# A change to a kernel

A Trainium2 kernel in raw Bass. Each change is traced through the code before it is run; then its result is given, and at the end why.

## The inputs

From the reference program:

~~~python
D_MODEL = 1024
BATCH = 1
SEQ = 1024
DEPTH = 1
DEC_BATCH = 8
DEC_SEQ = 8
PAST_LEN = 512
PAGE_SIZE = 128
DIFF_HEADS = 8
DIFF_HEAD_DIM = 64
DIFF_V_DIM = 2 * DIFF_HEAD_DIM
ROT_DIM = DIFF_HEAD_DIM // 4
ROPE_THETA = 500000.0
Q_BLOCK = 128
RET_HEADS = 4
RET_KEY_DIM = 256
RET_VALUE_DIM = 512
RET_THETA = 10000.0
RET_CHUNK = 128
FFN_HIDDEN = ((8 * D_MODEL // 3 + 255) // 256) * 256
NORM_EPS = 1e-5
NEG_INF = -1e30
DIFF_QK_W = DIFF_HEADS * 2 * DIFF_HEAD_DIM
DIFF_V_W = DIFF_HEADS * DIFF_V_DIM
RET_QK_W = RET_HEADS * RET_KEY_DIM
RET_V_W = RET_HEADS * RET_VALUE_DIM
IN_WIDTHS = (DIFF_QK_W, DIFF_QK_W, DIFF_V_W, RET_QK_W, RET_QK_W, RET_V_W, RET_V_W, D_MODEL, D_MODEL)
IN_W = sum(IN_WIDTHS)
kernel_name = "hybrid_diffattn_retention_decode_step"
F32 = jnp.float32
_drawn_inputs = setup_inputs
def setup_inputs(seed: int = 0) -> dict:
    key = jax.random.key(seed)
    ks = jax.random.split(key, 24)
    n_pages = PAST_LEN // PAGE_SIZE
    n_used = DEC_BATCH * n_pages
    n_phys = n_used + n_used // 4
    page_table = jax.random.permutation(ks[0], n_phys)[:n_used].reshape(DEC_BATCH, n_pages).astype(jnp.int32)
    def nrm(k, shape, scale):
        return scale * jax.random.normal(k, shape, F32)
    return {
        "x_prompt": nrm(ks[1], (BATCH, SEQ, D_MODEL), 1.0),
        "x_sample": nrm(ks[2], (DEC_BATCH, DEC_SEQ, D_MODEL), 1.0),
        "cache_k": nrm(ks[3], (DEPTH, n_phys, PAGE_SIZE, DIFF_HEADS, 2, DIFF_HEAD_DIM), 1.0),
        "cache_v": nrm(ks[4], (DEPTH, n_phys, PAGE_SIZE, DIFF_HEADS, DIFF_V_DIM), 1.0),
        "state_ret": nrm(ks[5], (DEPTH, DEC_BATCH, RET_HEADS, RET_KEY_DIM, RET_VALUE_DIM), 0.5),
        "page_table": page_table,
        "norm_mix_g": 1.0 + nrm(ks[6], (DEPTH, D_MODEL), 0.02),
        "w_in": nrm(ks[7], (DEPTH, D_MODEL, IN_W), D_MODEL ** -0.5),
        "b_gate": nrm(ks[8], (DEPTH, 2 * D_MODEL), 0.02),
        "lambda_q1": nrm(ks[9], (DEPTH, DIFF_HEAD_DIM), 0.1),
        "lambda_k1": nrm(ks[10], (DEPTH, DIFF_HEAD_DIM), 0.1),
        "lambda_q2": nrm(ks[11], (DEPTH, DIFF_HEAD_DIM), 0.1),
        "lambda_k2": nrm(ks[12], (DEPTH, DIFF_HEAD_DIM), 0.1),
        "subln_g": 1.0 + nrm(ks[13], (DEPTH, DIFF_V_DIM), 0.02),
        "w_pa": nrm(ks[14], (DEPTH, DIFF_V_W, D_MODEL), DIFF_V_W ** -0.5),
        "w_pb": nrm(ks[15], (DEPTH, RET_V_W, D_MODEL), RET_V_W ** -0.5),
        "w_o": nrm(ks[16], (DEPTH, D_MODEL, D_MODEL), D_MODEL ** -0.5),
        "norm_ffn_g": 1.0 + nrm(ks[17], (DEPTH, D_MODEL), 0.02),
        "w_gu": nrm(ks[18], (DEPTH, D_MODEL, 2 * FFN_HIDDEN), D_MODEL ** -0.5),
        "w_down": nrm(ks[19], (DEPTH, FFN_HIDDEN, D_MODEL), FFN_HIDDEN ** -0.5),
        "norm_final_g": 1.0 + nrm(ks[20], (D_MODEL,), 0.02),
    }
def setup_inputs(seed=0):
    import zlib
    import numpy as np
    out = dict(_drawn_inputs(seed))
    spreads = {}
    factors = {'b_gate': 8.0,
     'lambda_q1': 8.0,
     'lambda_k1': 8.0,
     'subln_g': 6.538,
     'norm_ffn_g': 4.284,
     'norm_final_g': 2.957}
    for name, (base, spread) in spreads.items():
        noise = np.random.default_rng([zlib.crc32(name.encode()), seed]).standard_normal(out[name].shape)
        drawn = base * np.exp(spread * noise) if base else spread * noise
        out[name] = __import__('jax').numpy.asarray(drawn.astype(out[name].dtype))
    for name, factor in factors.items():
        out[name] = (out[name] * factor).astype(out[name].dtype)
    return out
~~~

## The kernel

This version passes the check below. Parts that the changes do not touch are left out, as marked.

~~~python
import math
from contextlib import ExitStack
import numpy as np
import concourse.bass as bass
from concourse import mybir
F = mybir.dt.float32
R = mybir.dt.float32r
I32 = mybir.dt.int32
BF = mybir.dt.bfloat16
ALU = mybir.AluOpType
ACT = mybir.ActivationFunctionType
AX = mybir.AxisListType
D = 1024
TP = 1024
DB, DS = 8, 8
TS = DB * DS
T = TP + TS
NT = TP // 128 + 1
SAMPLE = NT - 1
KD = D // 128
PAST, PAGE = 512, 128
NPG = PAST // PAGE
N_PHYS = 40
DH, DHD, DV = 8, 64, 128
RH, RK, RV = 4, 256, 512
# ... lines 26 to 28 left out
NEG = -1e30
EPS = 1e-5
LAM_INIT = 0.8 - 0.6 * math.exp(-0.3 * 0)
WN = 512
# ... lines 33 to 38 left out
QA, KA, VA, QR, KR, VR = 0, 1024, 2048, 3072, 4096, 5120
PW = N_TM * WN
# ... lines 41 to 50 left out
HT, HC = T // 2, T // 4
# ... lines 52 to 80 left out
        self.i, self.per, self.at = i, per, self.n
# ... lines 82 to 92 left out
def hybrid_layer(nc, x_prompt, x_sample, cache_k, cache_v, state_ret, page_table, norm_mix_g, w_in, b_gate,
# ... lines 94 to 100 left out
    proj = nc.dram_tensor("proj", [T, PW], F).ap()
# ... lines 102 to 132 left out
    def activations(n, st):
        return (sb(f"xt_h{n}", [128, KD, T], R, st), sb(f"xt_l{n}", [128, KD, T], R, st),
                sb(f"xs_hl{n}", [128, KD, 128], R, st), sb(f"acc{n}", [128, NT * D], F, st))
    st = ExitStack()
    xt_h1, xt_l1, xs_hl1, acc1 = activations(1, st)
# ... lines 138 to 141 left out
    x_rows = acc1[:, :].rearrange("p (t d) -> p t d", d=D)
    h_rows = acc2[:, :].rearrange("p (t d) -> p t d", d=D)
    m_t = acc2[:, 0:KD * T].rearrange("p (k n) -> p k n", n=T)
    psum = ctx.enter_context(nc.psum_tensor("psum", [128, 8, 512], F))
# ... lines 146 to 163 left out
    roped = sem("roped")
    stored = [sem(f"stored{s}") for s in range(3)]
# ... lines 166 to 183 left out
    def load_half(sp, src, h, nk=KD):
# ... lines 185 to 197 left out
    def load_w_in(sp, i, w):
        col = i * (2 * WN) + w * WN
        src = w_in[0].rearrange("(k p) n -> p k n", p=128)[:, :, bass.ds(col, WN)]
# ... lines 201 to 279 left out
    def dve_rstd(dve, tag, t):
# ... lines 281 to 283 left out
        nc.vector.tensor_scalar(v, v, 1.0 / D, EPS, ALU.mult, ALU.add).then_inc(s["variance"], 1)
# ... lines 285 to 289 left out
        dstep.done(nc.vector.tensor_scalar(z, z, -0.5, 1.5, ALU.mult, ALU.add))
# ... lines 291 to 294 left out
    def scaled_rows(tag, t):
        p = rows(t)
        return x_rows[0:p, t, :] if tag == "mix" else edge[0:p, t % 2 * D:(t % 2 + 1) * D]
    def dve_scale_tile(dve, tag, src, t, place=None):
# ... lines 299 to 301 left out
        nc.vector.scalar_tensor_tensor(scaled_rows(tag, t), src[0:p, t, :], rstd[0:p, t:t + 1], gain[0:p, 0:D], ALU.mult,
# ... lines 303 to 323 left out
    def dve_low_tile(dve, tag, t, place, xh, xl, xs):
        for b in range(2):
            g = place(b)
            dve.wait_ge(norm_sems[tag]["high"], 2 * t + b + 1)
            ks = slice(4 * b, 4 * b + 4)
# ... lines 329 to 333 left out
    def pe_token_tile(pe, xh, xl, xs, s, split, g, nk=KD, ready=None, ahead=None, behind=None):
        for t in range(NT):
# ... lines 336 to 339 left out
            for k in range(nk):
# ... lines 341 to 345 left out
                at = slice(t * 128, t * 128 + 128)
                if t == SAMPLE:
                    passes = ((xs[:, k, :], w_h), (xs[:, k, :], w_l))
                else:
                    passes = ((xh[:, k, at], w_h), (xl[:, k, at], w_h), (xh[:, k, at], w_l))
                for n, (x, w) in enumerate(passes):
# ... lines 352 to 356 left out
    def pe_feature_tile(pe, xh, xl, s, split, g, order=range(4), free=None, ready=None, beside=None):
        for j, m in enumerate(order):
# ... lines 359 to 362 left out
            for k in range(KD):
                if beside is not None:
                    beside(j, k)
# ... lines 366 to 369 left out
                for n, (w, x) in enumerate(((w_h, xh), (w_h, xl), (w_l, xh))):
                    for c, (a, width) in enumerate(CHUNKS):
# ... lines 372 to 378 left out
    def sp_load_gain(sp, g):
        sp.dma_start(gain[:, 0:D], g.partition_broadcast(128)).then_inc(gain_loaded, 16)
# ... lines 381 to 385 left out
    def sp_project(sp):
# ... lines 387 to 401 left out
        for s in range(3):
            sp.sem_inc(stored[s], 16)
        sp.wait_ge(mix_full, 2 * NT)
        sp.wait_ge(const_loaded, 32)
        sp.dma_start(pages, page_table.rearrange("(o b) n -> o (b n)", o=1)).then_inc(const_loaded, 16)
        sp.wait_ge(const_loaded, 48)
        sp_att_constants(sp)
        def store(i, j, t, n_roped, n_raw):
            u = NT * j + t
            if n_roped is not None:
                sp.wait_ge(roped, n_roped)
            if n_raw is not None:
                sp.wait_ge(raw_ready, n_raw)
            col = i * (2 * WN) + j * WN
            sp.dma_start(proj[t * 128:t * 128 + rows(t), bass.ds(col, WN)],
                         edge[0:rows(t), u % 3 * WN:(u % 3 + 1) * WN]).then_inc(stored[u % 3], 16)
        def tiles(first, n, rotate, roped_before):
            with sp.Fori(first, first + n) as i:
                for j in range(2):
                    for t in range(NT):
                        if rotate:
                            store(i, j, t, (i - first) * (2 * NT) + (roped_before + NT * j + t + 1), None)
                        elif t == SAMPLE:
                            store(i, j, t, (i - first) * 2 + (roped_before + j + 1), None)
                        else:
                            store(i, j, t, None, i * (2 * NT) + (NT * j + t + 1))
# ... lines 428 to 433 stand in the diff
        for s in range(3):
            sp.wait_ge(stored[s], 16 * (1 + N_TM * NT // 3))
        sp_gates(sp)
    VR_I = 5
    G_TM = 0
    def pe_project(pe):
        pe.wait_ge(ident_loaded, 16)
        pe_norm_tile(pe, "mix", 0, lambda b: b)
# ... lines 442 to 456 left out
    def act_project(act):
# ... lines 458 to 466 left out
        with act.Fori(0, W_KR // 2) as i:
            for u in range(2 * NT):
                t, g = u % NT, G_TM + u
                act.wait_ge(bank_full, i * (2 * NT) + (g + 1))
                act.wait_ge(stored[u % 3], i * (16 * 6) + 16 * (u // 3 + 1))
# ... lines 472 to 482 left out
        act.wait_ge(roped, 8 * NT + 6)
        act_gates(act)
    dstep = Count(dve_step)
    def dve_project(dve):
# ... lines 487 to 496 left out
        def combine(i, u, n_half):
            p = edge[0:TS, u % 3 * WN:(u % 3 + 1) * WN]
            dve.wait_ge(half_ready, n_half)
            return nc.vector.tensor_tensor(p, p, edge[0:TS, 2560:3072], ALU.add)
        def rotate_diff(u):
# ... lines 502 to 511 left out
            nc.vector.tensor_tensor(slot[:, :, 0:16], by_cos, by_sin, ALU.add).then_inc(roped, 1)
        def rotations(first, n, rotate, roped_before):
            with dve.Fori(first, first + n) as i:
                dstep.loop(i - first, 2 * NT + 2)
                for u in range(2 * NT):
                    dve.wait_ge(raw_ready, i * (2 * NT) + (u + 1))
                    dve.wait_ge(roped, (i - first) * (2 * NT) + (roped_before + u))
# ... lines 519 to 523 left out
        def copies(first, n):
            with dve.Fori(first, first + n) as i:
                for j in range(2):
                    combine(i, NT * j + SAMPLE, i * 2 + (j + 1)).then_inc(roped, 1)
# ... lines 528 to 533 left out
        dve.wait_ge(roped, 8 * NT + 6)
        dve.wait_ge(a_ready, 2 * DH)
        dve_gates(dve)
    NQ = TP // 128
    STEPS = DH * NQ
    HALF = TP // 2
# ... lines 540 to 543 left out
    def att_view(width):
        x = acc1[:, att_at[0]:att_at[0] + width]
        att_at[0] += width
        assert att_at[0] <= NT * D
        return x
    prob = att_view(2 * TP).rearrange("p (c n) -> p c n", c=2)
    mix = att_view(TP)
    mix_t = att_view(TP)
# ... lines 552 to 565 left out
    lam_step = sem("lam_step")
    mask_ready = sem("mask_ready")
# ... lines 568 to 611 left out
    def sp_att_constants(sp):
        sp.dma_start(causal, c_causal).then_inc(att_const, 16)
        for n, v in enumerate((lambda_q1, lambda_q2, lambda_k1, lambda_k2)):
# ... lines 615 to 617 left out
    def att_rows(half, col):
        h, c = divmod(half, 2)
        return proj[c * HALF:(c + 1) * HALF, col + h * 128:col + (h + 1) * 128].rearrange("(b p) d -> p b d", p=128)
    def sp_load_qk(sp, m):
# ... lines 622 to 624 left out
        sp.dma_start(qk_in[m % 2], att_rows(half, {"K": KA, "Q": QA}[kind])).then_inc(qk_loaded[m % 2], 16)
# ... lines 626 to 629 left out
    def sp_vr_attention(sp):
        def store_unit(u):
            i, j, t = VR_I + u // (2 * NT), u // NT, u % NT
            if t == SAMPLE:
                sp.wait_ge(roped, 8 * NT + 2 + j + 1)
            else:
                sp.wait_ge(raw_ready, G_VR + u + 1)
            sp.dma_start(proj[t * 128:t * 128 + rows(t), VR + j * WN:VR + (j + 1) * WN],
                         edge[0:rows(t), u % 3 * WN:(u % 3 + 1) * WN]).then_inc(stored[u % 3], 16)
# ... lines 639 to 642 left out
        def copy_rows(n):
            t = n // 2
            dst, dst_new, col = ((k_prompt[0, 0].rearrange("t h c d -> t (h c d)"),
                                  k_sample[0].rearrange("b t h c d -> (b t) (h c d)"), KA),
# ... lines 647 to 649 left out
            sp.dma_start(out, proj[t * 128:t * 128 + rows(t), col:col + D]).then_inc(copied, 16)
# ... lines 651 to 655 left out
        for n in range(STEPS):
# ... lines 657 to 672 left out
            if n == 3:
                sp.wait_ge(s_norm, 5)
                sp.dma_start(a_t.rearrange("(h e) n -> e h n", e=DV)[:, :, TP:T], o_square).then_inc(s_a_stored, 16)
# ... lines 676 to 686 left out
    def pe_vr_attention(pe):
# ... lines 688 to 704 left out
        def scores(n):
# ... lines 706 to 711 left out
            for a in range(0, (qb + 1) * 128, 512):
                width = min(512, (qb + 1) * 128 - a)
                for c in range(2):
                    r = slice(c * DHD, (c + 1) * DHD)
# ... lines 716 to 743 left out
        pe.wait_ge(s_out_read, DB)
# ... lines 745 to 751 left out
        pe.wait_ge(mask_ready, 2)
# ... lines 753 to 766 left out
    def act_vr_attention(act):
# ... lines 768 to 775 left out
        def keys(x):
# ... lines 777 to 789 left out
        keys(("K", 0))
# ... lines 791 to 794 left out
        for n in range(STEPS):
# ... lines 796 to 812 left out
            if n in X_AT and X_AT[n][0] == "K":
                keys(X_AT[n])
        for u in UNITS_OF[STEPS]:
            act_token_unit(act, W_VR, u)
    def act_att_constants(act):
        act.wait_ge(att_const, 96)
        nc.scalar.copy(causal_b, causal).then_inc(mask_ready, 1)
        nc.scalar.copy(ident_b, ident[:, :]).then_inc(mask_ready, 1)
        act.wait_ge(lam_step, 1)
        nc.scalar.activation(lam_exp[:, :], lam_sum[:, :], ACT.Exp).then_inc(lam_step, 1)
    def dve_att_constants(dve):
# ... lines 824 to 826 left out
        nc.vector.tensor_reduce(lam_sum[:, :], lam_prod, AX.X, ALU.add).then_inc(lam_step, 1)
    def dve_lambda(dve):
        dve.wait_ge(lam_step, 2)
        dstep.done(nc.vector.tensor_tensor(neg_lam[:, :], lam_exp[:, 1:2], lam_exp[:, 0:1], ALU.subtract))
        dstep.wait(dve)
        dstep.done(nc.vector.tensor_scalar(neg_lam[:, :], neg_lam[:, :], -LAM_INIT, None, ALU.add))
        dstep.done(nc.vector.tensor_scalar(sub_gain[:, :], sub_gain[:, :], 1.0 - LAM_INIT, None, ALU.mult))
        dstep.wait(dve)
    def dve_vr_attention(dve):
# ... lines 836 to 841 left out
        def weights(n):
# ... lines 843 to 852 left out
            nc.vector.scalar_tensor_tensor(mix[:, 0:width], prob[:, 1, 0:width], coef[:, :], prob[:, 0, 0:width],
                                           ALU.mult, ALU.add).then_inc(mix_ready, 1)
# ... lines 855 to 865 left out
        def norm_begin(half):
            v, y, z = o_var[:, :], o_rstd[:, :], o_newton[:, :]
            dve.wait_ge(out_read, 4 * half + 4)
            dstep.done(nc.vector.tensor_scalar(v, o_square_sum[half % 2][:, :], 1.0 / DV, EPS, ALU.mult, ALU.add))
# ... lines 870 to 872 left out
            dstep.done(nc.vector.tensor_scalar(y.bitcast(I32), o_seed[:, :], -1.0, float(0x5f3759df), ALU.mult, ALU.add))
            dstep.wait(dve)
            newton_step(v, y, z, -3.0)
        def newton_step(v, y, z, c):
# ... lines 877 to 880 left out
            dstep.done(nc.vector.scalar_tensor_tensor(y, z, c, y, ALU.add, ALU.mult))
# ... lines 882 to 888 left out
        def combine_unit(u):
            p = edge[0:TS, u % 3 * WN:(u % 3 + 1) * WN]
            dve.wait_ge(half_ready, 2 * VR_I + u // NT + 1)
            nc.vector.tensor_tensor(p, p, edge[0:TS, 2560:3072], ALU.add).then_inc(roped, 1)
# ... lines 893 to 917 left out
        norm_end(2 * DH - 1)
        for n in (STEPS - 1, STEPS):
            for u in UNITS_OF[n]:
                if u % NT == SAMPLE:
                    combine_unit(u)
        outputs(X_LAST)
    W_KR, W_VR = 6, 10
    G_KR = NT * W_KR
# ... lines 926 to 933 stand in the diff
    k_new_t = acc1[:, 5120:5632].rearrange("p (h t) -> p h t", h=DH)
    s_prob = acc1[:, 5632:5632 + PAST + DS]
    q_wide = acc1[:, 6152:6440]
    s_comb = acc1[:, 6440:6504]
    comb = acc1[:, 6504:6578]
    s_mix_t = acc1[:, 6656:6976].rearrange("p (b n) -> p b n", n=TS)
    pages = acc1[0:1, 6976:6976 + DB * NPG].bitcast(I32)
    o_rows = acc1[:, 7168:7424]
    o_new = acc1[:, 7680:8192].rearrange("p (h t) -> p h t", h=DH)
    page_t = [acc1[:, 8192 + 512 * s:8192 + 512 * (s + 1)] for s in range(2)]
    v_own = gain[0:DS, 0:D]
    rope_flat = rope_diff[:, :, :, :].rearrange("p t s d -> p (t s d)")
    rope_cos = [acc1[:, 7424 + 128 * s:7424 + 128 * (s + 1)] for s in range(2)]
    rope_sin = [rope_flat[:, 128 * s:128 * (s + 1)] for s in range(2)]
    new_loaded = sem("new_loaded")
    vo_loaded = sem("vo_loaded")
    rope_loaded = [sem("rope_loaded0"), sem("rope_loaded1")]
    pg_loaded = [sem(f"pg_loaded{s}") for s in range(4)]
    new_full = sem("new_full")
# ... lines 953 to 963 left out
    s_out_full = sem("s_out_full")
# ... lines 965 to 971 left out
    class Beside:
        def __init__(self, steps):
            self.steps = steps
            self.at = next(steps, None)
        def to(self, kg):
            while self.at is not None and self.at < kg:
                self.at = next(self.steps, None)
    def pe_token_groups(pe, w0):
        for u in range(VR_UNITS):
# ... lines 981 to 983 left out
            for k in range(KD):
                if t == 0 and k % 4 == 0:
                    pe.wait_ge(w_split, 2 * w + k // 4 + 1)
                at, s = slice(t * 128, t * 128 + 128), w % 2
                if t == SAMPLE:
                    passes = ((xs_hl1[:, k, :], w_h), (xs_hl1[:, k, :], w_l))
                else:
                    passes = ((xt_h1[:, k, at], w_h), (xt_l1[:, k, at], w_h), (xt_h1[:, k, at], w_l))
                for n, (x, wt) in enumerate(passes):
# ... lines 993 to 997 left out
    def act_token_unit(act, w0, u):
        t, g = u % NT, NT * w0 + u
        act.wait_ge(bank_full, g + 1)
        act.wait_ge(stored[u % 3], 16 * (g // 3 + 1))
        nc.scalar.copy(edge[0:rows(t), u % 3 * WN:(u % 3 + 1) * WN],
                       psum[0:rows(t), VB + u % 2, :]).then_inc(raw_ready, 1)
        act.wait_ge(raw_ready, g + 1)
        if t == SAMPLE:
            act.wait_ge(roped, 4 * NT + 2 + u // NT * NT if w0 == W_KR else 8 * NT + 2 + u // NT)
# ... lines 1007 to 1030 stand in the diff
            for u in range(VR_UNITS):
# ... lines 1032 to 1068 stand in the diff
        sp_load_v(sp, 0)
        beside.to(math.inf)
        sp.wait_ge(s_out_t_full, DB)
        sp_load_v(sp, 1)
    def pe_kr_decode(pe):
        groups = pe_token_groups(pe, W_KR)
        def project(n):
            for _ in range(n):
                next(groups)
        def page(s, p):
            pe.wait_ge(pg_loaded[p], 16 * (2 * s + 1))
            for e in range(2):
                pe.wait_ge(page_ready, max(8 * s + 2 * p + e - 1, 0))
                for h in range(4):
                    last = nc.tensor.transpose(psum[:, PT_ + e, h * 128:(h + 1) * 128],
                                               ring[p][:, (4 * e + h) * 128:(4 * e + h + 1) * 128], ident[:, :])
# ... lines 1085 to 1104 left out
        def weights(s):
            pe.wait_ge(s_comb_ready, s + 1)
            pe.wait_ge(s_mix_ready, s)
            for b in range(NPG + 1):
                m = 128 if b < NPG else DS
# ... lines 1110 to 1112 left out
        def outputs(s):
            pe.wait_ge(s_mix_ready, s + 1)
            pe.wait_ge(s_out_read, s)
            pe.wait_ge(vo_loaded, 16 * (s + 1))
            for p in range(NPG + 1):
                if p < NPG:
                    pe.wait_ge(pg_loaded[p], 16 * (2 * s + 2))
                for j in range(4):
                    out, cols = psum[32 * j:32 * j + 16, BQ, 0:256], slice(256 * j, 256 * j + 256)
                    if p < NPG:
                        last = nc.tensor.matmul(out, s_mix_t[:, p, 16 * j:16 * j + 16], ring[p][:, cols],
                                                start=p == 0, stop=False)
# ... lines 1125 to 1131 stand in the diff
                last = nc.tensor.transpose(psum[:, BQ, e * 128:(e + 1) * 128], o_rows[:, e * 128:(e + 1) * 128], ident[:, :])
            last.then_inc(s_out_t_full, 1)
        project(4)
        pe.wait_ge(bank_free, RING + G_KR)
        pe.wait_ge(new_loaded, 48)
        for b, x in enumerate((k_new, q_new)):
            for h in range(DH):
                last = nc.tensor.transpose(psum[:, b, h * TS:(h + 1) * TS], x[:, h * 128:(h + 1) * 128], ident[0:TS, 0:TS])
            last.then_inc(new_full, 1)
# ... lines 1141 to 1143 left out
        for s in range(DB):
            for p in range(NPG):
# ... lines 1146 to 1149 left out
            scores(s, NPG - 1)
# ... lines 1151 to 1158 left out
    def act_kr_decode(act):
# ... lines 1160 to 1168 left out
        act.wait_ge(new_full, 1)
        nc.scalar.copy(k_new_t, psum[:, 0, :].rearrange("p (h t) -> p h t", h=DH)).then_inc(new_t_ready[0], 1)
        beside = Beside(unit_steps())
        for s in range(DB):
            at = dec_kg(s)
            for p in range(NPG):
                beside.to(at + 5 * p)
                page(s, p)
            beside.to(at + 22)
            act.wait_ge(s_max, s + 1)
            act.wait_ge(s_mix_full, s)
            nc.scalar.activation(s_prob, psum[:, ST:ST + 2, :].rearrange("p b n -> p (b n)")[:, 0:PAST + DS],
# ... lines 1181 to 1191 stand in the diff
    def dve_kr_decode(dve):
        def rotate(u):
            p, t = rows(u % NT), u % NT
            flat = edge[0:p, u % 3 * WN:(u % 3 + 1) * WN]
            pair = flat.rearrange("p (h j c) -> p h j c", c=2, j=RK // 2)
            by_cos = edge[0:p, 1536:2048].rearrange("p (h j c) -> p h j c", c=2, j=RK // 2)
            by_sin = edge[0:p, 2048:2560].rearrange("p (h j c) -> p h j c", c=2, j=RK // 2)
            cos = rope_cos[u % 2][0:p].unsqueeze(1).to_broadcast([p, 2, RK // 2])
            sin = rope_sin[u % 2][0:p].unsqueeze(1).to_broadcast([p, 2, RK // 2])
            dve.wait_ge(raw_ready, G_KR + u + 1)
            dve.wait_ge(rope_loaded[u % 2], 32 * (u // 2 + 1))
            dve.wait_ge(roped, 4 * NT + 2 + u)
            if t == SAMPLE:
                own = edge[0:TS, u % 3 * WN:(u % 3 + 1) * WN]
                dve.wait_ge(half_ready, W_KR + u // NT + 1)
                dstep.done(nc.vector.tensor_tensor(own, own, edge[0:TS, 2560:3072], ALU.add))
# ... lines 1208 to 1214 left out
            nc.vector.tensor_tensor(pair[:, :, :, 1], by_cos[:, :, :, 1], by_sin[:, :, :, 1], ALU.add).then_inc(roped, 1)
# ... lines 1216 to 1220 left out
        dve.wait_ge(roped, 4 * NT + 2)
        dstep.done(nc.vector.memset(q_wide, 0.0))
        dve.wait_ge(new_loaded, 48)
        dstep.done(nc.vector.scalar_tensor_tensor(s_sign, comb[:, TS + 1:TS + 2], neg_lam[:, :], comb[:, TS:TS + 1],
                                                  ALU.mult, ALU.add))
        dve.wait_ge(new_full, 2)
# ... lines 1227 to 1229 left out
        def widen(s):
            dve.wait_ge(s_full, s)
            for c in range(2):
                r = slice(c * DHD, (c + 1) * DHD)
# ... lines 1234 to 1238 left out
        beside = Beside(unit_steps())
        widen(0)
        for s in range(DB):
            at = dec_kg(s)
            beside.to(at + 20)
            flat = psum[:, ST:ST + 2, :].rearrange("p b n -> p (b n)")
            dve.wait_ge(s_full, s + 1)
            dstep.done(nc.vector.tensor_tensor(flat[:, PAST:PAST + DS], flat[:, PAST:PAST + DS], comb[:, TS + 2:TS + 2 + DS],
                                               ALU.add))
            dstep.wait(dve)
            nc.vector.tensor_reduce(neg_max[0][:, 0:1], flat[:, 0:PAST + DS], AX.X, ALU.max, negate=True).then_inc(s_max, 1)
            if s + 1 < DB:
# ... lines 1251 to 1255 left out
            nc.vector.tensor_scalar(s_comb, comb[:, 0:TS], s_recip, s_sign, ALU.mult, ALU.mult).then_inc(s_comb_ready, 1)
            beside.to(at + 32)
# ... lines 1258 to 1265 left out
        dve.wait_ge(s_out_read, DB)
        dstep.wait(dve)
        nc.vector.tensor_tensor(o_square, o_new, o_new, ALU.mult).then_inc(s_norm, 1)
        beside.to(math.inf)
    def dve_kr_variance(dve):
        dve.wait_ge(s_norm, 2)
        nc.vector.tensor_scalar(o_square, psum[:, SN, :].rearrange("p (h t) -> p h t", h=DH), 1.0 / DV, EPS,
                                ALU.mult, ALU.add).then_inc(s_norm, 1)
# ... lines 1274 to 1281 left out
    BT, BO, BU, BR, BG, BN, BA = 0, 1, 2, 3, 4, 6, 7
# ... lines 1283 to 1287 left out
    def fm_view(p, *shape):
        width = math.prod(shape)
        x = acc1[0:p, fm_at[0]:fm_at[0] + width]
        fm_at[0] += width
        assert fm_at[0] <= NT * D
# ... lines 1293 to 1301 left out
    nr_rows = fm_view(128, RV)
# ... lines 1303 to 1310 left out
    for half in ("high", "low"):
        sb(f"under_{half}", [128, KD * T], F, st)
# ... lines 1313 to 1317 left out
    SG0 = 2 * T
# ... lines 1319 to 1359 left out
    nr_read = sem("nr_read")
# ... lines 1361 to 1363 left out
    def gate_bank(q):
        return {3 * ROWS - 2: BA, 3 * ROWS - 1: BG}.get(q, BG + q % 2)
# ... lines 1366 to 1379 left out
    def sample_rows(x, i):
        return x[i * RV:(i + 1) * RV, TP:T].rearrange("(b e) n -> e b n", e=128)
    def sp_gates(sp):
# ... lines 1383 to 1385 left out
        def load_inputs(i):
            sp.wait_ge(ns_ready, 2 * DB * i)
            for x, col in ((nq_in, QR), (nk_in, KR)):
                sp.dma_start(x, proj[TP:T, i * RK + col:(i + 1) * RK + col]).then_inc(n_loaded, 16)
            sp.dma_start(n_decay, c_ret_new[i]).then_inc(n_loaded, 16)
            sp.dma_start(n_qdec, c_ret_qdec[i]).then_inc(n_loaded, 16)
            sp.dma_start(nv_in, proj[TP:T, i * RV + VR:(i + 1) * RV + VR]).then_inc(n_loaded, 16)
# ... lines 1393 to 1400 left out
        def store_gate(row):
            s = row % 2
            sp.wait_ge(gate_ready, row + 1)
            sp.dma_start(gates[row * 128:(row + 1) * 128, :], edge[:, s * T:(s + 1) * T]).then_inc(gate_stored[s], 16)
        def load_decay(i):
            if i >= 2:
                sp.wait_ge(rnorm_ready, NC * (i - 1))
                sp.wait_ge(state_ready, 2 * NC * (i - 1))
                sp.wait_ge(ns_ready, 2 * DB * (i - 1))
            sp.dma_start(decay[i % 2], c_ret[i]).then_inc(rd_loaded[i % 2], 16)
        def load_chunk(c):
# ... lines 1412 to 1415 left out
            for x, col in ((rq_in, QR), (rk_in, KR)):
                sp.dma_start(x, proj[n * 128:(n + 1) * 128, i * RK + col:(i + 1) * RK + col]).then_inc(rc_loaded, 16)
        def load_values(c):
            sp.wait_ge(upd_full, 2 * c)
            i, n = divmod(c, NC)
            sp.dma_start(rv_in, proj[n * 128:(n + 1) * 128, i * RV + VR:(i + 1) * RV + VR]).then_inc(rv_loaded, 16)
        def own_rows(g, j, width, col):
            row = TP + 32 * (g % 2) + DS * j
            return proj[row:row + DS, g // 2 * width + col:(g // 2 + 1) * width + col]
# ... lines 1425 to 1442 left out
        def gate_steps():
# ... lines 1444 to 1496 left out
            sp.dma_start(edge[:, SG:SG + T], gates[G_A:G_A + 128, :]).then_inc(sg_loaded, 16)
# ... lines 1498 to 1511 left out
        beside = Beside(gate_steps())
        beside.to(LAG + 2)
        load_chunk(1)
        for c in range(CHB):
            at = chunk_kg(c)
# ... lines 1517 to 1541 left out
    def pe_gates(pe):
        def sample_piece(row, x):
# ... lines 1544 to 1559 left out
            if (r, x) == (1, 6):
                pe.wait_ge(ns_ready, 8 * g)
                if m == 1:
                    pe.wait_ge(np_ready, i + 1)
                    pe.wait_ge(nq_ready, i + 1)
                    nc.tensor.matmul(psum[:, BA, :], np_t, nv_in, start=True, stop=False)
                for j in range(4):
                    pe.wait_ge(ns_loaded[j], 16 * (g + 1))
                for b in range(KT):
                    for j in range(4):
                        last = nc.tensor.matmul(psum[32 * j:32 * j + 16, BA, :], q_own[:, b, g % 2 * 4 + j, :],
                                                n_state[j][:, b, :], start=m == 5 and b == 0, stop=b == KT - 1)
                last.then_inc(nr_full, 1)
            if (r, x) in UPDATES:
                pair, b = UPDATES[r, x]
                if (pair, b) == (0, 0):
                    pe.wait_ge(own_ready, g + 2)
                    pe.wait_ge(own_v_loaded, 64 * (g + 1))
                    pe.wait_ge(nr_read, 3 * i + (1 if m == 1 else 3))
                pe.wait_ge(ns_ready, 8 * g + 4 * pair + 2 * b)
                for q, bank in enumerate((BN, BA)):
# ... lines 1581 to 1583 left out
            if (m, x) == (7, 4):
                pe.wait_ge(nn_ready, i + 1)
                pe.wait_ge(ns_ready, 2 * DB * (i + 1))
                for v in range(VT):
                    last = nc.tensor.transpose(psum[:, BN, v * 128:(v + 1) * 128], nr_rows[:, v * 128:(v + 1) * 128],
                                               ident[:, :])
                last.then_inc(nrr_full, 1)
        def last_row():
            row = ROWS - 1
            w, m, s = W_FM + row // 4, row % 4, row // 4 % 2
            for k in range(KD):
                for c, (a, width) in enumerate(CHUNKS):
                    q = 3 * row + c
                    if k == 0 and c == 1:
                        pe.wait_ge(ns_ready, 2 * DB * RH)
# ... lines 1599 to 1601 left out
                    for n, (wt, x) in enumerate(((w_h, xt_h1), (w_h, xt_l1), (w_l, xt_h1))):
# ... lines 1603 to 1609 left out
        def gate_groups():
            for q in range(3 * ROWS - 3):
# ... lines 1612 to 1619 left out
                for k in range(KD):
# ... lines 1621 to 1623 left out
                    for n, (wt, x) in enumerate(((w_h, xt_h1), (w_h, xt_l1), (w_l, xt_h1))):
# ... lines 1625 to 1697 left out
    def act_gates(act):
        def sample_piece(row, x):
# ... lines 1700 to 1709 left out
            if (m, x) == (1, 9):
                act.wait_ge(nr_full, 2 * i + 1)
                act.wait_ge(nrr_full, i)
                nc.scalar.copy(nr_rows, psum[:, BA, :]).then_inc(nr_read, 1)
            if (m, x) == (5, 11):
                act.wait_ge(nr_read, 3 * i + 2)
                nc.scalar.activation(psum[:, BA, :], nr_rows, ACT.Square, accum_out=nr_var).then_inc(nr_read, 1)
        def unit(q):
# ... lines 1718 to 1720 left out
            if row < 16:
# ... lines 1722 to 1727 left out
                nc.scalar.copy(edge[:, row % 2 * T + a:row % 2 * T + a + width],
# ... lines 1729 to 1731 left out
            else:
# ... lines 1733 to 1737 left out
                nc.scalar.activation(edge[:, row % 2 * T + a:row % 2 * T + a + width], psum[:, gate_bank(q), 0:width],
# ... lines 1739 to 1755 left out
        beside = Beside(gate_steps())
# ... lines 1757 to 1766 left out
        beside.to(LAG - 7)
        chunk_t(0)
        chunk_decay(0)
        for c in range(CHB):
            at = chunk_kg(c)
            beside.to(at + 4)
# ... lines 1773 to 1777 left out
            beside.to(at + 11)
# ... lines 1779 to 1781 left out
        beside.to(math.inf)
    def dve_root(dve):
# ... lines 1784 to 1787 left out
        dstep.done(nc.vector.tensor_scalar(y.bitcast(I32), root_seed, -1.0, float(0x5f3759df), ALU.mult, ALU.add))
        dstep.wait(dve)
        for c in (-3.0, -12.0, -768.0):
            dstep.done(nc.vector.scalar_tensor_tensor(z, y, v, y, ALU.mult, ALU.mult))
            dstep.wait(dve)
            dstep.done(nc.vector.scalar_tensor_tensor(y, z, c, y, ALU.add, ALU.mult))
# ... lines 1794 to 1796 left out
    def dve_gates(dve):
        def sample_piece(row, x):
# ... lines 1799 to 1818 left out
            if (r, x - 2) in UPDATES:
                pair, b = UPDATES[r, x - 2]
                dve.wait_ge(rd_loaded[i % 2], 16 * (i // 2 + 1))
                dve.wait_ge(nr_full, g + 1)
                for q, bank in enumerate((BN, BA)):
                    dve.wait_ge(nu_full, 8 * g + 4 * pair + 2 * b + q + 1)
                    s = n_state[2 * pair + q][:, b, :]
                    nc.vector.scalar_tensor_tensor(s, s, decay[i % 2][:, 131:132], psum[:, bank, :], ALU.mult,
                                                   ALU.add).then_inc(ns_ready, 1)
# ... lines 1828 to 1837 stand in the diff
                dve_root(dve)
                nc.vector.tensor_scalar(nr_rows, nr_rows, root_y, None, ALU.mult).then_inc(nn_ready, 1)
                dve.wait_ge(nn_ready, i + 1)
            if (m, x) == (7, 6):
                dve.wait_ge(nrr_full, i + 1)
                dve.wait_ge(ng_loaded, 16 * (i + 1))
                turned = psum[:, BN, :].rearrange("p (v j r) -> p v j r", v=VT, r=32)
                for h in range(2):
                    rows_h = nr_gate[:, :, 32 * h:32 * h + 32].rearrange("p v (j t) -> p v j t", t=DS)
                    last = nc.vector.tensor_tensor(rows_h, turned[:, :, :, 8 * h:8 * h + 8], rows_h, ALU.mult)
                last.then_inc(n_ready, 1)
        def unit(q):
            row, c = divmod(q, 3)
            a, width = CHUNKS[c]
            raw = edge[:, row % 2 * T + a:row % 2 * T + a + width]
# ... lines 1853 to 1875 left out
        beside = Beside(gate_steps())
# ... lines 1877 to 1882 left out
        def new_state(c, k):
# ... lines 1884 to 1889 left out
            else:
                last = nc.vector.scalar_tensor_tensor(state[:, k, :], state[:, k, :], decay[i % 2][:, 130:131],
                                                      psum[:, BU, :], ALU.mult, ALU.add)
# ... lines 1893 to 1898 left out
        def normalise(c):
            dve.wait_ge(rsq_ready, c + 1)
            dstep.done(nc.vector.tensor_scalar(root_v, r_sq[c % 2], 1.0 / RV, EPS, ALU.mult, ALU.add))
# ... lines 1902 to 1905 left out
        beside.to(LAG - 3)
        between(0)
        for c in range(CHB):
            at = chunk_kg(c)
            beside.to(at + 4)
# ... lines 1911 to 1913 left out
            beside.to(at + 7)
            normalise(c)
            beside.to(at + 9)
            new_state(c, 1)
            beside.to(at + 16)
            if c + 1 < CHB:
                between(c + 1)
        beside.to(math.inf)
        gated(CHB - 1)
        dve_refill(dve, 0, KD - 1)
    XIN = [T, 0]
    h_keep = nc.dram_tensor("h_keep", [T, D], F).ap()
    tails = []
    for kind, dt in (("f", F), ("r", R)):
        st = ExitStack()
        for half in ("high", "low"):
            sb(f"tail_{kind}_{half}", [128, KD * T], F, st)
        tails.append(sb(f"tail_{kind}", [128, KD * 128 + NT * D], dt, st))
# ... lines 1932 to 1937 left out
    part_a, part_b = edge[:, 0:HT], edge[:, HT:T]
    def part_c(n):
        return edge[:, T * (1 + n % 2):T * (1 + n % 2) + HT]
    def part_d(n):
        return edge[:, T * (1 + n % 2) + HT:T * (2 + n % 2)]
# ... lines 1943 to 1967 left out
    def x_piece(name, k, low):
        if name[0] == "T":
# ... lines 1970 to 1982 left out
    m_source = [edge[:, 0:T], edge[:, T:2 * T], gain[:, :]]
    SG = 2 * T
# ... lines 1985 to 1987 left out
    UNITS = D // 128
# ... lines 1989 to 2004 left out
    def refill_source(q, n):
        return acc1[:, n % 3 * T:n % 3 * T + T] if q == 0 else m_source[n % 3]
    def sp_refill(sp, q, k):
# ... lines 2008 to 2010 left out
        src = [a_t, r_t[0:D, :], r_t[D:2 * D, :]][q]
        sp.dma_start(refill_source(q, n), src[k * 128:(k + 1) * 128, :]).then_inc(xin_loaded[n % 3], 16)
    def act_refill(act, q, k):
# ... lines 2014 to 2021 left out
        else:
            act.wait_ge(merged, (N_MERGE - 1) * UNITS + k + 1)
            nc.scalar.copy(xs_hl2[:, k, 0:TS], m_t[:, k, TP:T])
            nc.scalar.copy(xt_h2[:, k, 0:TP], m_t[:, k, 0:TP]).then_inc(xh_ready, 1)
    def dve_refill(dve, q, k):
# ... lines 2027 to 2031 left out
        else:
            nc.vector.tensor_tensor(xs_hl2[:, k, TS:2 * TS], m_t[:, k, TP:T], xs_hl2[:, k, 0:TS].bitcast(F), ALU.subtract)
            nc.vector.tensor_tensor(xt_l2[:, k, 0:TP], m_t[:, k, 0:TP], xt_h2[:, k, 0:TP].bitcast(F),
                                    ALU.subtract).then_inc(xt_ready, 1)
    def sp_finish(sp):
        load_w(sp, W_PB)
        for q in range(N_MERGE):
            for f in range(UNITS):
                n = q * UNITS + f
                if n:
                    sp.wait_ge(merged, n)
                    row = (G_B if q else G_A) + f * 128
                    sp.dma_start(edge[:, SG:SG + T], gates[row:row + 128, :]).then_inc(sg_loaded, 16)
# ... lines 2045 to 2066 left out
        def store_h(n):
            sp.wait_ge(v_done, v_step(n, "h"))
            sp.dma_start(h_t[n * 128:(n + 1) * 128, :], edge[:, T * (1 + n % 2):T * (2 + n % 2)]).then_inc(h_stored[n % 2], 16)
# ... lines 2070 to 2112 left out
    def pe_finish(pe):
# ... lines 2114 to 2143 left out
        def product(n, name, x):
# ... lines 2145 to 2151 left out
            for c in range(2):
                at = slice(HC * c, HC * (c + 1))
# ... lines 2154 to 2289 left out
    def dve_finish(dve):
        dve.wait_ge(state_stored, 16 * RH)
        for q in range(N_MERGE):
            for f in range(UNITS):
# ... lines 2294 to 2305 left out
                if q:
                    nc.vector.tensor_tensor(m_t[:, f, :], m_t[:, f, :], edge[:, SG:SG + T], ALU.add).then_inc(merged, 1)
# ... lines 2308 to 2311 left out
        def add_rows(t, n, g, half):
# ... lines 2313 to 2318 left out
            nc.vector.tensor_tensor(h, h, psum[0:rows(t), g % RING, :], ALU.add).then_inc(bank_free, 1)
# ... lines 2320 to 2381 left out
        def fast_steps(n, name):
            a, b, c, d = part_a, part_b, part_c(n), part_d(n)
            if name == "S2":
# ... lines 2385 to 2387 left out
                nc.vector.tensor_tensor(halves(b), both(n, "S2"), halves(a), ALU.add).then_inc(v_done, 1)
            if name == "A12":
                dve.wait_ge(op_done, operand(n, "A12") + 1)
                dve.wait_ge(h_stored[n % 2], 16 * (1 + n // 2))
                nc.vector.tensor_tensor(halves(c), both(n, "A12"), halves(a), ALU.add).then_inc(v_done, 1)
                dve.wait_ge(s_done, s_step(n, "sig"))
                nc.vector.tensor_tensor(c, c, a, ALU.mult).then_inc(v_done, 1)
            if name == "S3":
                dve.wait_ge(op_done, operand(n, "S3") + 1)
                dve.wait_ge(v_done, v_step(n, "g"))
                nc.vector.tensor_tensor(halves(a), both(n, "S3"), halves(b), ALU.add).then_inc(v_done, 1)
            if name == "S1":
                dve.wait_ge(op_done, operand(n, "S1") + 1)
                dve.wait_ge(v_done, v_step(n, "u3"))
                nc.vector.tensor_tensor(halves(d), both(n, "S1"), halves(a), ALU.add).then_inc(v_done, 1)
                nc.vector.tensor_tensor(halves(b), both(n, "S1"), halves(b), ALU.add).then_inc(v_done, 1)
# ... lines 2404 to 2409 left out
            if name == "S4":
                dve.wait_ge(op_done, operand(n, "S4") + 1)
                dve.wait_ge(v_done, v_step(n, "u4"))
                nc.vector.tensor_tensor(halves(b), both(n, "S4"), halves(b), ALU.add).then_inc(v_done, 1)
# ... lines 2414 to 2482 left out
def tables():
# ... lines 2484 to 2502 left out
    comb = (np.arange(TS)[None, :] == ((i // 32 + i % 32 // 16 * 4) * DS + tok)[:, None]).astype(f)
    own = np.where(np.arange(DS)[None, :] <= tok[:, None], 0.0, NEG)
    comb = np.concatenate([comb, (i // DS % 2 == 0)[:, None], (i // DS % 2 == 1)[:, None], own], 1).astype(f)
# ... lines 2506 to 2544 left out
~~~

## The check

Each version is built for the chip and then run in the instruction-level simulator with its race detector on. The run must end, and the outputs must be finite and agree with the reference within bounds. A version can fail by a data race, a semaphore race, a deadlock, NaN or inf, wrong values, a read of memory that it has not written, or a refusal by the build. The simulator fills memory that was never written with NaN and refuses most reads of bytes that still belong to an earlier tile.

## Change 1, to the kernel above

~~~diff
--- before.py
+++ after.py
@@ -428,6 +428,7 @@
                         if t == 4:
                             load_w_in(sp, i, j + 2)
         tiles(0, 2, True, 0)
+        sp_load_decode(sp)
         tiles(2, 1, False, 4 * NT)
         sp_kr_decode(sp)
         sp_vr_attention(sp)
@@ -926,8 +927,9 @@
     DEC_AHEAD, DEC_BEAT = 8, 35
     assert DEC_AHEAD + DEC_BEAT * DB == VR_UNITS * KD
     ST, SN, PT_, BM, BQ = 0, 1, 2, 4, 5
+    PAGES_OUT = NPG + 1
     ring = [acc1[:, D * s:D * (s + 1)] for s in range(4)]
-    q_new, k_new = acc1[0:TS, 0:D], acc1[0:TS, D:2 * D]
+    q_new, k_new = acc1[0:TS, 8192:8192 + D], acc1[0:TS, 4096:4096 + D]
     ones_sq = acc1[:, 2048:2176]
     o_square = acc1[:, 4096:4608].rearrange("p (h t) -> p h t", h=DH)
     q_new_t = acc1[:, 4608:5120].rearrange("p (h t) -> p h t", h=DH)
@@ -1007,24 +1009,36 @@
             nc.scalar.copy(edge[0:TS, 2560:3072], psum[TS:2 * TS, VB + u % 2, :]).then_inc(half_ready, 1)
             act.wait_ge(half_ready, w0 + u // NT + 1)
         act.sem_inc(bank_free, 1)
+    def load_rope(sp, u):
+        if u >= 2:
+            sp.wait_ge(roped, 4 * NT + 2 + u - 1)
+        for n, x in enumerate((rope_cos, rope_sin)):
+            sp.dma_start(x[u % 2], c_rope_ret[u % NT, :, n, :]).then_inc(rope_loaded[u % 2], 16)
+    def page_numbers(sp, s):
+        return [sp.value_load(pages[0:1, s * NPG + p:s * NPG + p + 1], min_val=0, max_val=N_PHYS - 1)
+                for p in range(NPG)]
+    def load_page(sp, p, number, cache):
+        sp.dma_start(ring[p], cache[bass.ds(number, 1), :, :].rearrange("o p d -> (o p) d")).then_inc(pg_loaded[p], 16)
+    key_pages = cache_k[0].rearrange("n p h c d -> n p (h c d)")
+    value_pages = cache_v[0].rearrange("n p h d -> n p (h d)")
+    first_pages = []
+    def sp_load_decode(sp):
+        for s in range(3):
+            sp.wait_ge(stored[s], 16 * (1 + 4 * NT // 3))
+        for x, col in ((q_new, QA), (k_new, KA)):
+            sp.dma_start(x, proj[TP:T, col:col + D]).then_inc(new_loaded, 16)
+        sp.dma_start(comb, c_comb).then_inc(new_loaded, 16)
+        first_pages.extend(page_numbers(sp, 0))
+        for p in range(NPG):
+            load_page(sp, p, first_pages[p], key_pages)
+        for u in range(2):
+            load_rope(sp, u)
     def sp_kr_decode(sp):
-        keys = cache_k[0].rearrange("n p h c d -> n p (h c d)")
-        vals = cache_v[0].rearrange("n p h d -> n p (h d)")
-        def load_rope(u):
-            if u >= 2:
-                sp.wait_ge(roped, 4 * NT + 2 + u - 1)
-            for n, x in enumerate((rope_cos, rope_sin)):
-                sp.dma_start(x[u % 2], c_rope_ret[u % NT, :, n, :]).then_inc(rope_loaded[u % 2], 16)
         def store_unit(u):
             w, t = W_KR + u // NT, u % NT
             sp.wait_ge(roped, 4 * NT + 2 + u + 1)
             sp.dma_start(proj[t * 128:t * 128 + rows(t), w * WN:(w + 1) * WN],
                          edge[0:rows(t), u % 3 * WN:(u % 3 + 1) * WN]).then_inc(stored[u % 3], 16)
-        def page_numbers(s):
-            return [sp.value_load(pages[0:1, s * NPG + p:s * NPG + p + 1], min_val=0, max_val=N_PHYS - 1)
-                    for p in range(NPG)]
-        def load_page(p, number, cache):
-            sp.dma_start(ring[p], cache[bass.ds(number, 1), :, :].rearrange("o p d -> (o p) d")).then_inc(pg_loaded[p], 16)
         def load_own(s):
             sp.dma_start(v_own, proj[TP + DS * s:TP + DS * (s + 1), VA:VA + D]).then_inc(vo_loaded, 16)
         def unit_steps():
@@ -1032,37 +1046,32 @@
                 yield 8 * u + 13
                 store_unit(u)
                 if u + 2 < VR_UNITS:
-                    load_rope(u + 2)
+                    load_rope(sp, u + 2)
                 if u % NT == 4:
                     load_w(sp, W_KR + u // NT + 2)
-        for u in range(2):
-            load_rope(u)
         for s in range(3):
             sp.wait_ge(stored[s], 16 * (1 + G_KR // 3))
-        for x, col in ((q_new, QA), (k_new, KA)):
-            sp.dma_start(x, proj[TP:T, col:col + D]).then_inc(new_loaded, 16)
-        sp.dma_start(comb, c_comb).then_inc(new_loaded, 16)
-        sp.wait_ge(mask_ready, 2)
-        sp.wait_ge(lam_step, 2)
         load_own(0)
         beside = Beside(unit_steps())
-        numbers = page_numbers(0)
+        numbers = first_pages
         for s in range(DB):
             at = dec_kg(s)
-            if s == 0:
-                sp.wait_ge(new_full, 2)
             for p in range(NPG):
-                load_page(p, numbers[p], keys)
+                if s:
+                    sp.wait_ge(s_out_full, PAGES_OUT * (s - 1) + p + 1)
+                    load_page(sp, p, numbers[p], key_pages)
+            if s:
+                sp.wait_ge(s_out_full, PAGES_OUT * s)
+                load_own(s)
             for p in range(NPG):
                 beside.to(at + 5 * p + 2)
                 sp.wait_ge(page_full, 8 * s + 2 * p + 2)
-                load_page(p, numbers[p], vals)
+                load_page(sp, p, numbers[p], value_pages)
             if s + 1 < DB:
-                numbers = page_numbers(s + 1)
-            beside.to(at + 30)
-            sp.wait_ge(s_out_full, s + 1)
-            if s + 1 < DB:
-                load_own(s + 1)
+                numbers = page_numbers(sp, s + 1)
+            beside.to(at + 29)
+        beside.to(at + 30)
+        sp.wait_ge(s_out_full, PAGES_OUT * DB)
         sp.wait_ge(half_scored, 8 * DB)
         for m in range(2):
             sp_load_qk(sp, m)
@@ -1125,7 +1134,7 @@
                     else:
                         last = nc.tensor.matmul(out, s_mix_t[0:DS, NPG, 16 * j:16 * j + 16], v_own[:, cols],
                                                 start=False, stop=True)
-            last.then_inc(s_out_full, 1)
+                last.then_inc(s_out_full, 1)
         def outputs_t(s):
             pe.wait_ge(s_rows_ready, s + 1)
             for e in range(2):
@@ -1181,11 +1190,11 @@
                                  ACT.Exp, bias=neg_max[0][:, 0:1], accum_out=sums[0][:, 0:1]).then_inc(s_exp, 1)
             beside.to(at + 25)
             act.wait_ge(s_mix_full, s + 1)
-            act.wait_ge(s_out_full, s)
+            act.wait_ge(s_out_full, PAGES_OUT * s)
             nc.scalar.copy(s_mix_t[:, 0:NPG, :], psum[:, BM, 0:NPG * TS].rearrange("p (b n) -> p b n", b=NPG))
             nc.scalar.copy(s_mix_t[0:DS, NPG, :], psum[0:DS, BM, NPG * TS:(NPG + 1) * TS]).then_inc(s_mix_ready, 1)
             beside.to(at + 29)
-            act.wait_ge(s_out_full, s + 1)
+            act.wait_ge(s_out_full, PAGES_OUT * (s + 1))
             act.wait_ge(s_out_t_full, s)
             nc.scalar.copy(o_rows, psum[:, BQ, 0:256]).then_inc(s_rows_ready, 1)
         beside.to(math.inf)
@@ -1828,10 +1837,7 @@
             if (m, x) == (5, 9):
                 dve.wait_ge(nr_full, 2 * (i + 1))
                 dve.wait_ge(nr_read, 3 * i + 1)
-                for j in range(4):
-                    own = slice(32 * j, 32 * j + 16)
-                    last = nc.vector.tensor_tensor(nr_rows[own, :], nr_rows[own, :], psum[own, BA, :], ALU.add)
-                last.then_inc(nr_read, 1)
+                nc.vector.tensor_tensor(nr_rows, nr_rows, psum[:, BA, :], ALU.add).then_inc(nr_read, 1)
             if (m, x) == (5, 15):
                 dve.wait_ge(nr_read, 3 * i + 3)
                 dstep.done(nc.vector.tensor_scalar(root_v, nr_var, 1.0 / RV, EPS, ALU.mult, ALU.add))
~~~

### Trace

1. The hunks, in order.
- `sp_project`: a call `sp_load_decode(sp)` between `tiles(0, 2, ...)` and `tiles(2, 1, ...)`.
- Constants: `PAGES_OUT = 5`; `q_new` moves to acc1 columns 8192:9216 and `k_new` to 4096:5120.
- Helpers `load_rope`, `page_numbers`, `load_page` are hoisted. `sp_load_decode` loads `q_new`, `k_new`, `comb`, four key pages and two rope tiles early, on `new_loaded`, `pg_loaded`, `rope_loaded`.
- `sp_kr_decode`: waits on `mask_ready`, `lam_step` and `new_full` are removed; key pages wait on `s_out_full` per page; `load_own(s)` moves; 30 becomes 29.
- `pe` `outputs`: `s_out_full` rises once per page.
- `act_kr_decode`: its `s_out_full` waits are scaled.
- `dve_gates`: four 16-row adds into `nr_rows` become one 128-row add from bank BA.

2. Are the Q and K rows in DRAM before the early read? The wait is `stored[s] >= 16 * (1 + 4 * NT // 3)` = 16·13 = 208. Units 0..35 give 12 stores per slot, plus the initial `sem_inc` of 16, so all 36 must land. Later stores from `tiles(2, 1)` are issued by SP after this wait, so they cannot supply the count. They write columns VA:VA+1024, apart from QA and KA. This closes.

3. Can the new wait stall SP for ever? The 36 stores wait only for `roped`. The weights of tiles 4 and 5 were requested by `load_w_in(sp, i, j + 2)` at i = 1, before the wait. PE, ACT and DVE can finish units 0..35 with nothing further from SP, so there is no cycle.

4. Is acc1 free of the normalised rows? SP passed `sp.wait_ge(mix_full, 2 * NT)` earlier, after PE's transposes of `x_rows`. The existing `pages` load into acc1 rests on the same wait. The page indices are loaded before `sp.wait_ge(const_loaded, 48)`, so `value_load` reads written bytes. The four values are kept across a one-trip `Fori` in `first_pages`; they are defined before it, and both the key and the value loads use them.

5. Do the early rope tiles overwrite a table in use? `rope_sin` lies in `rope_flat`, the view of `rope_diff`, which `rotate_diff` reads for units 0..35. The final add `by_cos, by_sin ... .then_inc(roped, 1)` consumes products of that table, the stores wait for `roped`, and SP waits for those stores. The `tiles(2, 1, False, ...)` pass has no rotation. `rope_cos` occupies 7424:7680, clear of `o_rows` and `o_new`. Two DMAs per slot give 32, as `dve.wait_ge(rope_loaded[u % 2], 32 * (u // 2 + 1))` asks.

6. Do the moved inputs collide? The ring is 0:4096, so key pages no longer touch `q_new` or `k_new`; that is why the `new_full` wait could go. `k_new` at 4096:5120 overlaps `o_square` and `q_new_t`. PE transposes `k_new`, then `q_new`; DVE waits `new_full, 2` ahead of the omitted lines that follow, and `o_square` comes at the end of decode. `k_new_t` at 5120 overlaps neither. `q_new` covers both `page_t` slots, which receive page transposes PE runs after its `q_new` transposes; TensorE matmuls complete in program order by the Trainium skill (the TensorE page). The printed parts close.

7. Per-page release counts. `last.then_inc(s_out_full, 1)` is now inside `for p in range(NPG + 1)`: five per s. At s = 1, p = 0 the wait is 1, at p = 3 it is 4, and `load_own(1)` waits 5. At s = 4 the waits are 16..19, then 20. At s = 7 they are 31..34, then 35; the end waits 40. Each count covers the last of four matmuls reading `ring[p]`, or `v_own`. ACT's `5 * s` guards `s_mix_t` and `5 * (s + 1)` guards the `o_rows` copy. `pg_loaded[p]` goes key 16(2s+1), value 16(2s+2), with a PE read between, so no two loads share an open count. `vo_loaded` rises once per s. Every printed wait on `s_out_full` is rescaled.

8. Does 29 in place of 30 open a cycle? With `at = 8 + 35 * s`, a step at 8u + 13 equals at + 29 for s = 0, u = 3: both 37. `while ... self.at < kg` leaves store 3 until after the waits for outputs(0). ACT reuses that edge slot at unit 6, whose matmuls begin at group 48, past the outputs ACT awaits at 37. No cycle appears; PE's exact placement is left out.

9. The wide add. Are rows 16..31 of each quadrant of BA written? `nc.tensor.matmul(psum[:, BA, :], np_t, nv_in, ...)` writes all 128 partitions, and the updates leave full-bank values that DVE reads as `psum[:, bank, :]`. At m = 5 the start matmuls write only 16 rows per quadrant; by the Trainium skill (the PSUM page) a start clears bits, not data, so the other rows hold old finite values. DVE waits `nr_full, 2 * (i + 1)`; ACT's square waits `nr_read, 3 * i + 2`, and PE's next update `3 * i + 3`.

10. Do those extra rows reach an output? The normalisation is per row with a positive variance. The transpose keeps rows as columns, and `turned[:, :, :, 8 * h:8 * h + 8]` with h in 0, 1 takes r = 0..15 only. One PSUM operand and one SBUF operand is legal for VectorE, and the count stays one. This closes.

11. The removed `mask_ready` and `lam_step` waits. They stood before `load_own(0)`, which writes `gain[0:DS, 0:D]`, and before the first pages. Do the staged `causal` and lambda rows lie in `gain` or in the ring? `sp_att_constants` is issued before the projection stores; ACT copies `causal` later and DVE reduces `lam_prod`. The definitions of `causal`, `lam_prod` and the lambda rows are left out, and so are the places where the constants are consumed. If they alias, a DMA would overwrite bytes ACT or DVE still reads. If `act_att_constants` comes before the unit copies, or the staging is elsewhere, the waits were redundant. The printed lines do not decide it.

12. Weighing. The counts, the relocated inputs, the rope overlay and the wide add all close. The riskiest new access is the early key-page load into `ring`: the wait `stored[s]` ≥ 208 and the move of `q_new` and `k_new` cover the printed users. The remaining hazard is a data race from step 11 on staging whose address is unprinted. No certain fault is established, so the forecast is a pass with a real reservation.

Verdict before the run: it passes the check (chance of passing: 60 in 100).

### Result

The version passed the check. It also gave the right result on a Trainium2 chip.

## Why change 1 passed

A near version failed with a data race:

~~~text
RaceCondition: Single-core race (core 0)
WRITE(acc1) without proper synchronization with prior op READ(acc1) which is PE instruction #2927, but this WRITE is only synchronized with PE instructions through #2896. The current op is SDMA packets on HWDGE queue of SP (qSPDynamicHW) engines 0,1,2,3,4,5,6,7,8,9,10,11,12,13,14,15 (#305 on engine 0).
Prior Instruction I-6399 :  PE Matmult wait:S[pg_loaded0]>=256 out=[dt.float32@psum_set+2560:[[4096, 16], [1, 256]]] in=[dt.float32@acc1_set:[[9216, 128], [1, 256]], dt.float32@acc1_set+6656:[[9216, 128], [1, 16]]] start_tensor_calc=True stop_tensor_calc=False tile_size=(128, 32) tile_position=(0, 0) 
[cut]
~~~

From that version to this one:

~~~diff
--- before.py
+++ after.py
@@ -1071,4 +1071,6 @@
                 numbers = page_numbers(sp, s + 1)
             beside.to(at + 29)
+        beside.to(at + 30)
+        sp.wait_ge(s_out_full, PAGES_OUT * DB)
         sp.wait_ge(half_scored, 8 * DB)
         for m in range(2):
~~~

The place where the near version broke is the end of decode. `s_out_full` now rises once per page, so each key-page refill of `ring[p]` at step s waits only for `PAGES_OUT * (s - 1) + p + 1`, and `load_own(s)` for `PAGES_OUT * s`. Those waits stand under `if s:` for s = 1 to 7, so the highest they reach is 35. They cover the value products of s = 0 to 6. Nothing inside the loop covers the five products of s = 7.

The line that does is `sp.wait_ge(s_out_full, PAGES_OUT * DB)`, 40, before SP goes on to `sp_load_qk` and the later loads into `acc1`.

The near version lacks exactly that line and the `beside.to(at + 30)` above it. Its message shows the result: an SP DMA writes `acc1` with nothing that orders it after a PE matmul that reads it. That matmul waits `pg_loaded0` at 256 = 16 · (2·7 + 2), so it is the value product of page 0 at s = 7. It reads `acc1` from column 0, 256 wide, which is `ring[0]`, with `s_mix_t` at 6656. `half_scored` did not order the write behind it. The message's cut leaves out the DMA's destination; the V load `sp_load_v(sp, 0)` is likely.

The trace in hindsight. The forecast was right. Step 7 decided it: it recounted the waits (1 to 4, 31 to 35, final 40) and named the final one, though it did not say what that wait alone protects. Step 12 put the main risk at the early key-page load; the near version's race is at the other end, in the last products' `s_mix_t`.

Step 8's 37 and step 2's 208 recount correctly. 

Step 11 rested on left-out lines, the places of `causal` and the lambda rows; the passing run settles that doubt for the checker. Steps 6 and 8 also left unprinted parts open, and the run found no race or deadlock there. The wide add of step 9 raised no complaint.

To carry over. When a once-per-step completion count becomes per-page and the refill waits move to the next step's start, check that the last step, which has no next refill, still has a wait for its full count before the buffer is reused.
